# A change to a kernel

A Trainium2 kernel in raw Bass. Each change is traced through the code before it is run; then its result is given, and at the end why.

## The inputs

From the reference program:

~~~python
D_MODEL = 1024
BATCH = 1
SEQ = 128
DEPTH = 1
DEC_BATCH = 1
DEC_SEQ = 512
PAST_LEN = 256
GRID_W = 64
D_MIX = D_MODEL
ML_WIDTH = D_MIX // 2
ML_HEADS = 4
ML_HEAD_DIM = ML_WIDTH // ML_HEADS
ML_CHUNK = 64
HY_WIDTH = D_MIX - ML_WIDTH
HY_ORDER = 2
HY_SHORT_K = 3
HY_EMB = 33
HY_BANDS = (HY_EMB - 1) // 2
HY_FILTER_HIDDEN = 64
HY_MOD_SHIFT = 0.05
N_GROUPS = 4
EXPERTS_PER_GROUP = 4
N_EXPERTS = N_GROUPS * EXPERTS_PER_GROUP
EXPERT_FF = 512
TOP_K_FINE = 2
N_MOD = 6
EPS = 1e-6
ML_QKVO_COLS = 4 * ML_WIDTH
ML_GATE_COLS = 4 * ML_HEADS
HY_COLS = (HY_ORDER + 1) * HY_WIDTH
IN_COLS = ML_QKVO_COLS + ML_GATE_COLS + HY_COLS
kernel_name = "hymba_mlstm_hyena_hmoe_diffusion_step"
~~~

The reference program's inputs, by name, type and shape:

~~~text
x_prompt: float32 [1, 128, 1024]
x_sample: float32 [1, 512, 1024]
state_C: float32 [1, 1, 2, 4, 128, 128]
state_n: float32 [1, 1, 2, 4, 128]
state_m: float32 [1, 1, 2, 4]
c: float32 [1, 1024]
c_ctx: float32 [1024]
w_ada: float32 [1, 1024, 6144]
b_ada: float32 [1, 6144]
g_norm: float32 [1, 4, 1024]
w_in: float32 [1, 1024, 3600]
ml_gate_bias: float32 [1, 4, 4]
ml_head_gain: float32 [1, 512]
hy_conv_w: float32 [1, 3, 1536]
hy_f_w1: float32 [1, 33, 64]
hy_f_b1: float32 [1, 64]
hy_f_w2: float32 [1, 64, 64]
hy_f_b2: float32 [1, 64]
hy_f_w3: float32 [1, 64, 2048]
hy_f_b3: float32 [1, 2048]
hy_decay: float32 [1, 2, 2, 512]
hy_bias: float32 [1, 2, 512]
w_out: float32 [1, 1024, 1024]
w_rc: float32 [1, 1024, 4]
b_rc: float32 [1, 4]
w_rf: float32 [1, 1024, 16]
b_rf: float32 [1, 16]
w_gate: float32 [1, 16, 1024, 512]
w_up: float32 [1, 16, 1024, 512]
w_down: float32 [1, 16, 512, 1024]
~~~

## The kernel

This version passes the check below. Parts that the changes do not touch are left out, as marked.

~~~python
from contextlib import ExitStack
import numpy as np
import concourse.bass as bass
from concourse import mybir
F32 = mybir.dt.float32
I32 = mybir.dt.int32
ALU = mybir.AluOpType
ACT = mybir.ActivationFunctionType
AX_X = mybir.AxisListType.X
P = 128
D = 1024
KD = D // P
CTX, LAT = 128, 512
TOK = CTX + LAT
NT = TOK // P
LT = LAT // P
H, DH = 4, 128
MW = H * DH
NB = MW // P
CH = 512
GATE0 = 4 * MW
HY0 = GATE0 + 4 * H
ORD = 2
FE, FH = 33, 64
GRID = 64
NG, NE, EPG = 4, 16, 4
FF = 512
LANE = 32
UNITS = 2 * H
ROWS = 36
# ... lines 31 to 33 left out
MINGROUPS = 2 * TOK // LANE
EARLY = 8
EPS = 1e-6
WARM = 4
SHIFT = 0.05
# ... lines 39 to 51 stand in the diff
    ang = np.pi * ((t[:, None] * (2 * t[None, :] + 1)) % (4 * CTX)) / (2 * CTX)
    out["dft_c"] = np.concatenate([np.cos(ang), np.sin(ang), np.cos(ang.T) / CTX, np.sin(ang.T) / CTX], axis=1)
    feats, pos = [], []
    bands = np.linspace(1e-4, (FE - 1) // 2 - 1, (FE - 1) // 2, dtype=np.float32)[None, :]
    for n in (CTX, LAT):
        t = np.linspace(0.0, 1.0, n, dtype=np.float32)[:, None]
        w = (2.0 * np.pi * np.arange(n, dtype=np.float32)[:, None] / n).astype(np.float32)
        rows = np.concatenate([t, np.cos(bands * w), -np.sin(bands * w)], axis=1)
        feats.append(rows[split] if n == LAT else rows)
        pos.append(t[split, 0] if n == LAT else t[:, 0])
    out["features"] = np.concatenate(feats, axis=0).T
    cols = np.zeros((P, 8))
    cols[:, 0:NT] = np.concatenate(pos).reshape(NT, P).T
    out["columns"] = cols
    out["ident"] = np.eye(P)
    i = np.arange(P)
    late = np.zeros((P, 4 * P + UNITS * P))
    late[:, 0:P] = np.where(i[:, None] <= i[None, :], 0.0, -BIG)
    late[:, P:2 * P] = np.where(i[:, None] >= i[None, :], 0.0, -BIG)
# ... lines 71 to 75 left out
    small = np.zeros((P, RC))
    small[:, 0:4] = [4, 3, 2, 1]
    small[:, 4:20] = 16 - np.arange(16)
    small[:, 20:20 + GROUPS + 2] = np.arange(GROUPS + 2)
    small[:, RC - NT - 1] = i // LANE
    small[:, RC - NT:RC] = LANES * (np.arange(NT)[None, :] * P + i[:, None])
    out["routing"] = small
    return {k: np.ascontiguousarray(v.astype(np.float32)) for k, v in out.items()}
CONST_NAMES = ["dft_l", "idft_l", "dft_c", "features",
               "columns", "ident", "late", "routing"]
# ... lines 86 to 88 left out
def emit(nc, a, stack):
# ... lines 90 to 93 left out
    ps = stack.enter_context(nc.psum_tensor("banks", [P, 8, 512], F32))
    def area(at, *shape, rows=P):
        n = int(np.prod(shape))
        ap = mem[0:rows, at:at + n]
        if len(shape) == 1:
            return ap
        names = "abcd"[:len(shape)]
        return ap.rearrange("p (" + " ".join(names) + ") -> p " + " ".join(names),
                            **{x: s for x, s in zip(names, shape)})
# ... lines 103 to 107 left out
    dft_l = area(W0, LT, 2, LAT // 2)
    idft_l = area(W0 + 2048, 2, 2, LAT)
    dft_c = area(W0 + 4096, 4, CTX)
    W1 = W0 + 6528
    spec_h = area(W1, ORD, 2, NT, MW)
    W2 = W1 + 10240
    part0 = area(W2, NT, MW)
    part2 = area(W2 + 2560, NT, MW)
    part1t = area(W2 + 5120, NB, TOK)
# ... lines 117 to 123 stand in the diff
    spec_xc = area(W5, 2, MW)
    W6 = W5 + 1280
    assert W6 == 49320
    x_raw = area(W2, NT, D)
    w3e = area(W2 + 5120, 4 * MW, rows=FH + 1)
    neg_decay = area(W3, 4 * MW)
# ... lines 130 to 132 left out
    window = area(W3 + 3968, 2, MW)
    ab = area(W4, 2, NT, MW)
    sq = [area(W4 + 5120, MW), area(W4 + 5632, MW), area(W6, MW), area(W6 + 512, MW)]
    lane_sums = [sq[2], area(W6 + 512, MW, rows=2 * LANE)]
    bias_rows = [area(W3 + 2048, MW, rows=1), area(W3 + 2688, MW, rows=1)]
    ytmp = area(W5, TOK, rows=FH)
    qtmp = area(W5 + 640, TOK, rows=FH)
    hy_bias_row = area(W5, ORD, MW, rows=1)
    norm_rows = [area(W2 + 7168, MW, rows=1), area(W6 + 1024, MW, rows=1)]
# ... lines 142 to 145 left out
    at = W6 + 1536
    sizes = {}
    def small(n, rows=P, shape=None):
        nonlocal at
        ap = area(at, *(shape or (n,)), rows=rows)
        at += n
        assert at <= WORDS
        return ap
    ident = small(128)
    ones = small(128)
    consts = small(8)
    rows1_at = at
# ... lines 158 to 160 left out
    mod = small(96, shape=(48, 2))
    scaleA = small(16, shape=(KD, 2))
    pack = small(64, shape=(4, 2, KD))
# ... lines 164 to 169 left out
    gate_pick = small(2 * ROWS, shape=(2, ROWS))
# ... lines 171 to 178 left out
    decb = small(40, shape=(UNITS, NT))
# ... lines 180 to 182 left out
    wrt = small(160, shape=(KD, 20))
# ... lines 184 to 194 left out
    kT = area(W1 + 2560, H, TOK)
# ... lines 196 to 202 left out
    o_sig = area(W4 + 2580, NT, MW)
    k_tok = area(W1, NT, MW)
# ... lines 205 to 218 left out
    squares = area(W4 + 1024, D)
# ... lines 220 to 222 left out
    h2buf = [area(W0 + 3088, D), area(W4 + 2580 + 2 * MW, D)]
# ... lines 224 to 226 left out
    h2T = area(W4 + 5144, 2, KD, P)
    assert W4 + 5144 + 2048 <= W6
# ... lines 229 to 240 left out
    def rt(*shape):
        n = int(np.prod(shape))
        ap = area(bufr[0], *shape)
# ... lines 244 to 246 left out
    rt_e, rt_d, before = rt(NT, NG), rt(NT), rt(NE, NT + 1)
# ... lines 248 to 257 left out
    max_dram = nc.dram_tensor("running_max", (2, H * TOK), F32, kind="Internal").ap()
    h2_dram = nc.dram_tensor("expert_input", (TOK, D), F32, kind="Internal").ap()
    y_dram = nc.dram_tensor("expert_output", ((GROUPS + 1) * LANE, D), F32, kind="Internal").ap()
    h2_quarters = h2_dram.rearrange("t (q c) -> (t q) c", q=LANES)
    names = """ld_setup ld_mlp ld_w3 ld_hybias ld_dft ld_x ld_late ld_gate ld_state ld_rowctx ld_rowlat
# ... lines 263 to 269 stand in the diff
        h_ready hsq hss hrs yml_ready yt_done yt_read wo_done wo_sq wo_ss wo_rs x2_sq x2_rs h2_ready h2t_done h2t_read
        lg_done rt_v rt_exp pos_done idx_done tiles_ready route_ready
        idx_taken xg_ready gu_done silu_ready act_ready at_t aT_d down_done y_a y_d
        comb_s comb_v comb_rs fin_ready y_final act_chain dve_chain pool_chain""".split()
    S = {n: sem(n) for n in names}
# ... lines 275 to 280 left out
    w_full = [[sem(f"w_full{h}{i}") for i in range(3)] for h in range(3)]
    w_ada_k = a["w_ada"][0].rearrange("(k p) n -> p k n", p=P)
    w_in_k = a["w_in"][0].rearrange("(k p) n -> p k n", p=P)
    w_out_k = a["w_out"][0].rearrange("(k p) n -> p k n", p=P)
# ... lines 285 to 294 stand in the diff
    freed.update({n: ("hy_done", NB * (i + 1)) for i, n in enumerate(HY_AT)})
    freed.update({CHUNK_Q: ("qk_done", NB), CHUNK_Q + 1: ("qk_done", 2 * NB), CHUNK_Q + 2: ("vo_done", NT),
                  CHUNK_Q + 3: ("vo_done", 2 * NT), CHUNK_OUT: ("wo_done", 2 * NT - 1),
                  CHUNK_OUT + 1: ("wo_done", 2 * NT)})
# ... lines 299 to 302 left out
        def link(ins, name=chain):
            count[name] = count.get(name, 0) + 1
            ins.then_inc(S[name], 1)
            eng.wait_ge(S[name], count[name])
            return ins
# ... lines 308 to 311 left out
    tiles_i = area(at + 0, 2 * 17, rows=1).bitcast(I32)
    idx_i = area(at + 34, GROUPS + 2).bitcast(I32)
    slot_i = area(at + 106, 2, NT).bitcast(I32)
    idx_now = [area(at + 116 + i, 1).bitcast(I32) for i in range(2)]
    idx_seen = area(at + 118, 1)
    assert at + 119 <= WORDS, at
    steps = [(0, 0), (1, 0)] + [s for k in range(LT) for s in ((0, 1 + k), (1, LT - k))]
    NSTEP = len(steps)
# ... lines 320 to 325 stand in the diff
    @block.sync
    def _(sp):
        sp.dma_start(ident, a["ident"]).then_inc(S["ld_setup"], 16)
        sp.dma_start(feat, a["features"]).then_inc(S["ld_mlp"], 16)
# ... lines 330 to 336 left out
        sp.dma_start(neg_decay, a["hy_decay"].rearrange("l o s c -> l (o s c)").broadcast_to((P, 4 * MW)))\
            .then_inc(S["ld_w3"], 16)
        for n, src in enumerate(chunks):
            if n >= 3:
                done, count = freed[n - 3]
                sp.wait_ge(S[done], count)
            piece = n in ADA_AT
            sp.dma_start(ada_slot[n % 3] if piece else slot[n % 3], src).then_inc(ring_full[n % 3], 16)
            if n == 1:
                sp.dma_start(dft_l.rearrange("p b h f -> p b (h f)"), a["dft_l"].rearrange("(b p) f -> p b f", p=P))\
                    .then_inc(S["ld_dft"], 16)
                sp.dma_start(dft_c.rearrange("p h t -> p (h t)"), a["dft_c"]).then_inc(S["ld_dft"], 16)
# ... lines 349 to 351 left out
            if n == 8:
                sp.wait_ge(S["ld_dft"], 32)
                sp.dma_start(idft_l.rearrange("p b h t -> p b (h t)"), a["idft_l"].rearrange("(b p) f -> p b f", p=P))\
                    .then_inc(S["ld_dft"], 16)
        def expert(e):
            srcs = (a["w_gate"][0, e].rearrange("(p k) f -> p k f", p=P), a["w_up"][0, e].rearrange("(p k) f -> p k f", p=P),
                    a["w_down"][0, e].rearrange("(k p) d -> p k d", p=P))
            for i, src in enumerate(srcs):
                shape = (FF // P, D) if i == 2 else (KD, FF)
                yield area(set_at[e % 3][i], *shape), src, w_full[e % 3][i]
        for i, (dst, src, full) in enumerate(expert(0)):
            done, count = (freed[CHUNK_Q + 3], ("num_ready", NSTEP), freed[CHUNK_OUT])[i]
            sp.wait_ge(S[done], count)
            sp.dma_start(dst, src).then_inc(full, 16)
        sp.wait_ge(S["wo_done"], 2 * NT)
        for dst, src, full in expert(1):
            sp.dma_start(dst, src).then_inc(full, 16)
        sp.wait_ge(S["h2_ready"], NT)
        for i, (dst, src, full) in enumerate(expert(2)):
            if i == 2:
                sp.wait_ge(h2_stored[0], 16 * 3)
            sp.dma_start(dst, src).then_inc(full, 16)
        sp.wait_ge(S["tiles_ready"], 2)
        for g in range(2):
            sp.dma_start(gr2[:, g, :], row_dram[6 + g:7 + g, :].broadcast_to((P, D))).then_inc(S["ld_gr2"], 16)
        for e in range(3, NE):
            used = sp.value_load(tiles_i[0:1, 15 + e:16 + e], min_val=2, max_val=GROUPS + 1)
            for (dst, src, full), done in zip(expert(e), ("gu_done", "gu_done", "down_done")):
                sp.wait_ge(S[done], used)
                sp.dma_start(dst, src).then_inc(full, 16)
        for t in range(NT):
            sp.wait_ge(S["fin_ready"], t + 1)
            dst = a["out_p"][0] if t == 0 else a["out_s"][0, (t - 1) * P:t * P, :]
            sp.dma_start(dst, fin[t]).then_inc(S["y_final"], 16)
        sp.wait_ge(S["y_final"], 16 * NT)
    @block.gpsimd
    def _(pool):
        link = linker(pool, "pool_chain")
# ... lines 390 to 404 left out
        pool.dma_start(rbias[:, 0:4], a["b_rc"].broadcast_to((P, 4))).then_inc(S["ld_route"], 16)
        pool.dma_start(rbias[:, 4:20], a["b_rf"].broadcast_to((P, 16))).then_inc(S["ld_route"], 16)
# ... lines 407 to 412 left out
        pool.dma_start(area(W6, 1536), a["late"]).then_inc(S["ld_late"], 16)
        pool.wait_ge(S["packT_ready"], 1)
        pool.dma_start(row_dram.rearrange("v (k p) -> (v k) p", p=P), packT).then_inc(S["rows_stored"], 16)
        last = (GROUPS + 1) * LANE
# ... lines 417 to 424 stand in the diff
        pool.dma_start(c_lat[:, :, :, 0:DH], a["state_C"][0, 0].rearrange("r h d e -> d r h e"))\
            .then_inc(S["ld_state"], 16)
        pool.dma_start(c_lat[:, :, :, DH:DH + 1], a["state_n"][0, 0].rearrange("r h (d o) -> d r h o", o=1),
                       allow_slow_non_contiguous=True)\
# ... lines 429 to 434 left out
        for d in range(2):
            if d:
                pool.wait_ge(S["gt_done"], 3)
            pool.dma_start(expo[d].rearrange("p h t j -> p (h t j)"), max_dram[d:d + 1, :].broadcast_to((P, H * TOK)))\
# ... lines 439 to 452 left out
        for i in range(3):
            pool.dma_start(row_ctx[i], row_dram[2 * i:2 * i + 1, :].broadcast_to((P, D))).then_inc(S["ld_rowctx"], 16)
        pool.dma_start(x2[:, 0, :], xp_t).then_inc(S["ld_x2"], 16)
        for i in range(3):
            pool.dma_start(row_lat[i], row_dram[2 * i + 1:2 * i + 2, :].broadcast_to((P, D)))\
# ... lines 458 to 479 left out
        with pool.Fori(1, pairs) as pair:
            for n in range(2):
                gather_rows(2 * pair + 1 + n, n)
# ... lines 483 to 498 left out
    def _(act):
        link = linker(act, "act_chain")
        A = act.activation
        for row, n, src in ((0, 48, a["b_ada"].rearrange("l (k p) -> (l k) p", p=P)),
# ... lines 503 to 505 left out
            act.dma_start(rows1[row:row + n, :], src).then_inc(S["ld_setup"], 16)
# ... lines 507 to 520 left out
        def ada_row(third):
            act.wait_ge(S["ada_done"], 4 * third + 4)
            link(A(ada_rows[third], ps[:, ADA_BANK[third], :], ACT.Copy), "ada_row")
# ... lines 524 to 540 left out
        def spectrum(o, g):
            act.wait_ge(S["filt_done"], 20 * o + 10 + g + 1)
            if g < 8:
                dst = spec_h[:, o, 1 - g // 4, (g % 4) // 2 * 2 + 1, :]
            else:
                dst = spec_h[:, o, 9 - g, NT - 1, :]
            link(A(dst, ps[:, 1 + (20 * o + 10 + g) % 4, :], ACT.Copy), "spec_read")
        win(0)
        for w in range(20):
# ... lines 550 to 553 left out
            if w % 10 == 9:
                act.wait_ge(S["sq_done"], 3 * o + 3)
                for i, rows in enumerate((P, 2 * LANE)):
                    link(A(lane_sums[i], ps[0:rows, 5 + i, :], ACT.Copy), "lanes_read")
# ... lines 558 to 570 left out
            if w == 10:
                ada_row(0)
        act.wait_ge(S["filt_read"], 28)
        ada_row(1)
        act.wait_ge(S["modA_ready"], 1)
        for n in range(0, 10, 2):
            act.wait_ge(S["xt_done"], n + 1)
            bank = 1 + n % 4
            if n == 0:
                for k in range(4):
                    link(A(hT[:, k, 0:CTX], ps[:, bank, k * P:(k + 1) * P], ACT.Identity,
                           scale=scaleA[:, k, 0:1], bias=mod[:, k, 0:1]), "xt_a" if k == 3 else "act_chain")
            else:
                k = n - 2
                link(A(hT[:, k, CTX:TOK], ps[:, bank, :], ACT.Identity, scale=scaleA[:, k, 1:2],
                       bias=mod[:, k, 1:2]), "xt_a")
        def taps(n):
            part, blk = ((2, 0, 1)[n // 4], n % 4)
            act.wait_ge(S["hy_done"], n + 1)
            if part != 2:
                act.wait_ge(S["taps_ready"], 2)
            if n >= 2:
                act.wait_ge(S["tp_done"], min(n - 1, 8))
            u = part1t[:, blk, :] if part == 1 else ubuf[:, n % 2, :]
            w = tap(part, blk, 1)
            b = 1 + 2 * (n % 2)
            link(A(u[:, CTX:TOK], ps[:, b, :], ACT.Copy, scale=w[0]))
            link(A(u[:, 0:CTX], ps[:, b + 1, 0:CTX], ACT.Copy, scale=w[1]), "conv_a")
        def untranspose(n):
            blk = n % 4
            dst = part2 if n < 4 else part0
# ... lines 602 to 620 stand in the diff
                act.wait_ge(S["qk_done"], NB * which + n + 1)
                b = 1 + 2 * (n % 2)
                s = DH ** -0.5 if which else 1.0
                link(A(dst[:, n, CTX:TOK], ps[:, b, :], ACT.Copy, scale=s))
# ... lines 625 to 642 stand in the diff
        def values(n):
            act.wait_ge(S["vo_done"], n + 1)
            link(A(v_aug[:, n, :, 0:DH], ps[:, 1 + n % 4, :].rearrange("p (h e) -> p h e", h=H), ACT.Copy), "vo_read")
        def out_gate(j):
            act.wait_ge(S["vo_done"], NT + j + 1)
# ... lines 648 to 666 left out
        for n, (t0, t1) in enumerate(((0, 3), (3, 5))):
            act.wait_ge(S["gt_done"], n + 2)
            src = ps[:, 5 + n, 0:(t1 - t0) * 4 * ROWS].rearrange("p (t q r) -> p t q r", q=4, r=ROWS)
            link(A(qcols[:, t0:t1, 0, :], src[:, :, 0, :], ACT.Copy))
            link(A(qcols[:, t0:t1, 1:4:2, :], src[:, :, 1:4:2, :], ACT.Exp))
            link(A(qfloor[:, t0:t1, :], src[:, :, 2, :], ACT.Exp), "qc_read")
        act.wait_ge(S["dec_done"], 1)
        link(A(decb, ps[:, 7, 0:UNITS * NT].rearrange("p (u t) -> p u t", t=NT), ACT.Copy), "qc_read")
# ... lines 675 to 678 left out
        for i in range(NSTEP):
# ... lines 680 to 682 left out
            if t:
                act.wait_ge(S["inter_done"], i - 1)
                for h in range(H):
                    b, c = half4(h)
                    link(A(num[t][:, H * d + h, :], ps[:, 4 + b, c:c + DH + 1], ACT.Copy,
# ... lines 688 to 771 left out
    def _(dve):
        link = linker(dve, "dve_chain")
        TT, TS, STT, CP = dve.tensor_tensor, dve.tensor_scalar, dve.scalar_tensor_tensor, dve.tensor_copy
# ... lines 775 to 800 left out
        for o in range(ORD):
            for w in range(10):
# ... lines 803 to 805 left out
                link(STT(ab[:, s, t, :], window[:, w % 2, :], SHIFT, ps[:, 1 + n % 4, :], ALU.add, ALU.mult),
# ... lines 807 to 810 left out
            def bias_rows_in():
# ... lines 812 to 815 left out
                for i, t in enumerate((1, 0)):
                    link(TT(ab[0:1, 0, t, :], ab[0:1, 0, t, :], bias_rows[i], ALU.add),
                         "dve_chain" if t else "ab_ready")
            for g in (1, 3, 5, 7):
# ... lines 820 to 828 left out
                part, blk = 1 - g // 4, (g % 4) // 2 * 2
                dve.wait_ge(S["filt_done"], n + 1)
                dve.wait_ge(S["spec_read"], 6 * o + g // 2 + 1)
                first, second = spec_h[:, o, part, blk + 1, :], ps[:, 1 + n % 4, :]
                link(TT(spec_h[:, o, part, blk, :], first, second, ALU.add))
                link(TT(first, second, first, ALU.subtract), "filt_read")
            dve.wait_ge(S["norm_cols"], o + 1)
            link(dve.reciprocal(inv_norm, ps[:, 6, 0:2 * NB].rearrange("p (i b) -> p i b", i=2)))
            taps = colsT[:, 80:116].rearrange("p (j b) -> p j b", j=3)[:, :, o * NB:(o + 1) * NB]
            for i in range(2):
                link(TT(gate_taps[:, o, i], taps, inv_norm[:, i, :].unsqueeze(1).broadcast_to((P, 3, NB)), ALU.mult),
                     "taps_ready" if i else "dve_chain")
        for t in range(3, NT):
            link(TS(x_raw[:, t, :], x_raw[:, t, :], xrs[:, t:t + 1], None, ALU.mult), "xn_ready")
        def ada_columns(third):
            dve.wait_ge(S["ada_t"], third + 1)
            lo = 16 * third
            src = ps[:, ADA_BANK[third], :].rearrange("p (b j q) -> p j b q", b=4, j=4)[:, :, :, 0:2]
            bias = colsT[:, lo:lo + 16].rearrange("p (j b) -> p j b", j=4).unsqueeze(3).broadcast_to((P, 4, 4, 2))
            return link(TT(mod[:, lo:lo + 16, :].rearrange("p (j b) g -> p j b g", j=4), src, bias, ALU.add),
                        "mod_ready")
        ada_columns(0)
        link(STT(scaleA, mod[:, 8:16, :], 1.0, colsT[:, 48:56].unsqueeze(2).broadcast_to((P, 8, 2)),
                 ALU.add, ALU.mult), "modA_ready")
        for n in range(1, 10, 2):
            dve.wait_ge(S["xt_done"], n + 1)
            bank = 1 + n % 4
            if n == 1:
                for k in range(4, 8):
                    link(TS(hT[:, k, 0:CTX], ps[:, bank, (k - 4) * P:(k - 3) * P], scaleA[:, k, 0:1],
                            mod[:, k, 0:1], ALU.mult, ALU.add), "xt_d" if k == 7 else "dve_chain")
            else:
# ... lines 861 to 867 stand in the diff
            b = 1 + 2 * (n % 2)
            ul = u[:, CTX:TOK].rearrange("p (r x) -> p r x", x=GRID)
            pl = ps[:, b, :].rearrange("p (r x) -> p r x", x=GRID)
            uc, pc = u[:, 0:CTX], ps[:, b + 1, 0:CTX]
            w0, w2 = tap(part, blk, 0), tap(part, blk, 2)
            link(STT(ul[:, :, 1:], pl[:, :, :-1], w0[0], ul[:, :, 1:], ALU.mult, ALU.add))
# ... lines 874 to 912 stand in the diff
            link(TT(p[1], xs, hs, ALU.mult))
            link(TT(p[2], xs, hc, ALU.mult))
# ... lines 915 to 921 stand in the diff
            return colsT[:, 48 + 8 * i:56 + 8 * i].unsqueeze(1).broadcast_to((P, 2, KD))
        def modv(i):
            return mod[:, 8 * i:8 * i + 8, :].rearrange("p k g -> p g k")
        link(TT(pack[:, 0], modv(2), gain(1), ALU.mult))
        link(STT(pack[:, 1], modv(4), 1.0, gain(2), ALU.add, ALU.mult))
        link(CP(pack[:, 2], modv(3)))
        link(TT(pack[:, 3], modv(5), gain(3), ALU.mult), "modB_ready")
        for t in range(NT):
# ... lines 930 to 942 stand in the diff
        dve.wait_ge(S["gt_done"], 1)
        for i, dst in enumerate((g_in, g_f)):
            link(TS(dst[:, CTX:TOK], ps[0:ROWS, 5 + i, :], gbias[:, i:i + 1], None, ALU.add))
            link(TS(dst[:, 0:CTX], ps[0:ROWS, 0, i * P:(i + 1) * P], gbias[:, i:i + 1], None, ALU.add),
                 "gt_read" if i else "dve_chain")
        link(STT(g_t, g_f, -1.0, g_f, ALU.mult, ALU.max), "row_a")
# ... lines 949 to 953 left out
        link(STT(g_f, g_f, 0.0, g_t, ALU.min, ALU.subtract))
        def scans(dst, op0, init_l, init_c, coef, src, op1):
            for r, turn in ((0, 1), (32, -1)):
                for lo, hi, init in ((0, CTX, init_c), (CTX, TOK, init_l)):
                    def cut(x):
                        y = x[r:r + H, lo:hi]
                        return y if turn == 1 else y[:, ::-1]
                    start = init if type(init) is float else init[r:r + H, :]
                    link(dve.tensor_tensor_scan(cut(dst), cut(coef), cut(src), start, op0, op1))
        scans(g_b, ALU.mult, 0.0, 0.0, g_q[:, 0, :], g_f, ALU.add)
        link(TT(g_in, g_in, g_b, ALU.subtract))
# ... lines 965 to 969 left out
        link(CP(mprev[0:H, 2:NT], g_m[0:H, CTX + P - 1:TOK - 1:P]))
# ... lines 971 to 976 left out
        link(TT(tiled[1], g_nm.rearrange("p (t j) -> p t j", j=P), mprev.unsqueeze(2).broadcast_to((ROWS, NT, P)),
                ALU.add))
        link(TT(g_q[:, 2, :], g_nm, g_b, ALU.subtract))
        link(TT(tiled[3], g_in.rearrange("p (t j) -> p t j", j=P), mend.unsqueeze(2).broadcast_to((ROWS, NT, P)),
                ALU.subtract))
        link(TT(mnew[0:H, 0:1], g_b[0:H, CTX - 1:CTX], g_m[0:H, CTX - 1:CTX], ALU.add))
        link(TT(mnew[32:ROWS, 1:2], g_b[32:ROWS, 0:1], g_m[32:ROWS, 0:1], ALU.add))
        link(TT(dec, mprev, mend, ALU.subtract), "m_ready")
        dve.wait_ge(S["iv_done"], 10)
        link(dve.memset(v_aug[:, :, :, DH:DH + 1], 1.0))
        dve.wait_ge(S["ld_route"], 80)
        for g, scaled in enumerate((wrt_ctx, wrt_lat)):
            link(TT(scaled, wrt, pack[:, 1, g, :].unsqueeze(2).broadcast_to((P, KD, 20)), ALU.mult))
            link(TT(shifted[:, g], wrt, pack[:, 2, g, :].unsqueeze(2).broadcast_to((P, KD, 20)), ALU.mult))
            link(dve.tensor_reduce(shift_sums[:, g, :], shifted[:, g].rearrange("p k n -> p n k"), AX_X, ALU.add),
                 "consts_ready" if g else "dve_chain")
        dve.wait_ge(S["ld_late"], 16)
        for d in range(2):
            dve.wait_ge(ld_max[d], 16)
            rows = expo[d].rearrange("p h t j -> p (h t) j")
            link(TT(rows, rows, mask[:, d, :].unsqueeze(1).broadcast_to((P, H * NT, P)), ALU.add), "e_ready")
        def keys(i):
# ... lines 999 to 1001 left out
            link(TT(kw[:, i % 2], k_tok[:, t, :].rearrange("p (h d) -> p h d", h=H),
# ... lines 1003 to 1030 left out
        for g, (t0, t1) in enumerate(((0, 1), (1, NT))):
            shape = (P, t1 - t0, 20)
# ... lines 1033 to 1035 left out
        for i in range(NSTEP):
# ... lines 1037 to 1047 left out
            src = ps[:, 2:4, 0:2 * (DH + 1)]
# ... lines 1049 to 1073 left out
        def residual(j):
# ... lines 1075 to 1086 left out
            for c in range(2):
                half = slice(c * CH, (c + 1) * CH)
# ... lines 1089 to 1127 left out
        nt_f, odd, pair = rt(NE), rt(1), rt(1)
# ... lines 1129 to 1189 left out
        def gather_parts(lo, hi, done):
            dve.wait_ge(S["idx_done"], done)
            link(CP(parts[:, lo:hi], ps[:, 6, lo:hi]), "rt_v")
        def row_indices(lo, hi, done):
            dve.wait_ge(S["idx_done"], done)
# ... lines 1195 to 1259 left out
    def _(pe):
        M = pe.matmul
        pe.wait_ge(S["ld_setup"], 112)
        pe.transpose(ps[:, 0, 0:120], rows1, ident[0:120, 0:120]).then_inc(S["setup_t"], 1)
        pe.transpose(ps[:, 7, 0:16], rows2, ident[0:16, 0:16]).then_inc(S["setup_t"], 1)
        pe.wait_ge(S["ld_mlp"], 80)
        for layer, (w, x) in enumerate(((w1sb, feat), (w2sb, hid1))):
# ... lines 1267 to 1269 left out
            M(ps[0:FH, 2 + 2 * layer, 0:CTX], w, x[:, 0:CTX], start=True, stop=True).then_inc(S["mlp_done"], 1)
# ... lines 1271 to 1276 left out
        def ada_piece(n):
            wait_chunk(ADA_AT[n])
            w, third = ada_slot[ADA_AT[n] % 3], n // 4
            if n == 8:
                pe.wait_ge(S["mod_ready"], 1)
            for half in range(2):
                k = 2 * (n % 4) + half
                for lane in range(4):
                    mm = M(ps[32 * lane:32 * lane + 32, ADA_BANK[third], :], cpad[:, k, :],
                           w[:, half, lane * CH:(lane + 1) * CH], start=k == 0, stop=k == KD - 1)
            mm.then_inc(S["ada_done"], 1)
# ... lines 1288 to 1292 left out
        def ada_turn(third):
            pe.wait_ge(S["ada_row"], third + 1)
            for b in range(4):
                mm = pe.transpose(ps[:, ADA_BANK[third], b * P:(b + 1) * P], ada_rows[third][:, b * P:(b + 1) * P], ident)
            mm.then_inc(S["ada_t"], 1)
# ... lines 1298 to 1308 left out
        def sum_squares(o, batch):
            w0, w1 = ((0, 2), (2, 6), (6, 10))[batch]
            pe.wait_ge(S["sq_ready"], 10 * o + w1)
            if o:
                pe.wait_ge(S["norm_sqrt"], 2 * o)
                pe.wait_ge(S["taps_ready"], o)
# ... lines 1315 to 1319 left out
        for o in range(ORD):
            for w in range(10):
# ... lines 1322 to 1328 left out
                if w in piece:
                    ada_piece(4 * o + piece.index(w))
# ... lines 1331 to 1333 left out
            for g in range(10):
                n = 20 * o + 10 + g
                b, part = filter_bank(n), 1 - g // 4
                if g == 5:
                    pe.wait_ge(S["ab_ready"], o + 1)
                if g >= 8:
                    mm = M(ps[:, b, :], dft_c[:, 9 - g, :], ab[:, 9 - g, 0, :], start=True, stop=True)
                else:
                    f, odd = (g % 4) // 2 * P, (1 - g % 2) if part == 0 else g % 2
                    for i in range(2):
                        tb = 2 * odd + i
                        mm = M(ps[:, b, :], dft_l[:, tb, part, f:f + P], ab[:, part, 1 + tb, :], start=i == 0, stop=i == 1)
# ... lines 1346 to 1351 left out
                if o and g == 4:
                    ada_turn(0)
                    ada_piece(7)
                if g == 7:
                    pe.wait_ge(S["norm_sqrt"], 2 * o + 2)
                    for i in range(2):
                        for blk in range(NB):
                            c = i * NB + blk
# ... lines 1360 to 1365 left out
        for n in range(10):
            b = 1 + n % 4
            if n >= 4:
                pe.wait_ge(S["xt_d" if n % 2 else "xt_a"], (n - 4) // 2 + 1)
            for q in range(4):
                t, k = (0, 4 * n + q) if n < 2 else (1 + q, n - 2)
                mm = pe.transpose(ps[:, b, q * P:(q + 1) * P], x_raw[:, t, k * P:(k + 1) * P], ident)
            mm.then_inc(S["xt_done"], 1)
        pe.wait_ge(S["xt_a"], 5)
        pe.wait_ge(S["xt_d"], 5)
        def channel_groups(w, blk, b, done, used=None):
            for k in range(KD):
                lhs = w[:, k, blk * P:(blk + 1) * P]
                M(ps[:, b, :], lhs, hT[:, k, CTX:TOK], start=k == 0, stop=k == KD - 1)
                mm = M(ps[:, b + 1, 0:CTX], lhs, hT[:, k, 0:CTX], start=k == 0, stop=k == KD - 1)
            mm.then_inc(S[done], 1)
        def to_tokens(n):
            pe.wait_ge(S["conv_d"], n + 1)
            if n >= 1:
# ... lines 1385 to 1434 stand in the diff
        project_qk(0)
        pe.wait_ge(S["ld_dft"], 48)
        pe.wait_ge(S["modB_ready"], 1)
        pe.transpose(ps[0:64, 0, 0:P], pack.rearrange("p v g k -> p (v g k)"), ident).then_inc(S["pack_t"], 1)
# ... lines 1439 to 1451 stand in the diff
        pe.wait_ge(S["qk_read"], NB)
# ... lines 1453 to 1470 stand in the diff
                           start=False, stop=True)
            mm.then_inc(S["iv_done"], 1)
        pe.wait_ge(S["ld_gate"], 112)
        for b, lo, hi in ((7, CTX, TOK), (0, 0, CTX)):
            for step in range(KD // LANES):
                for lane in range(LANES):
                    k = lane * (KD // LANES) + step
# ... lines 1478 to 1490 stand in the diff
        for i in range(2):
            M(ps[0:ROWS, 5 + i, :], gate_pick[:, i, :], gate_parts[:, CTX:TOK], start=True, stop=True)
            mm = M(ps[0:ROWS, 0, i * P:(i + 1) * P], gate_pick[:, i, :], gate_parts[:, 0:CTX], start=True, stop=True)
        mm.then_inc(S["gt_done"], 1)
        pe.wait_ge(S["qk_read"], 2 * NB + NT)
        def value_group(n):
            w = wait_chunk(CHUNK_Q + 2)
# ... lines 1498 to 1502 left out
        def out_gate_half(i):
            w, t, first = wait_chunk(CHUNK_Q + 3), out_tiles[i // 2], i % 2 == 0
# ... lines 1505 to 1514 left out
        for n, (t0, t1) in enumerate(((0, 3), (3, 5))):
            for t in range(t0, t1):
                for q in range(4):
                    c = ((t - t0) * 4 + q) * ROWS
                    mm = pe.transpose(ps[:, 5 + n, c:c + ROWS], g_q[:, q, t * P:(t + 1) * P], ident[0:ROWS, 0:ROWS])
# ... lines 1520 to 1529 left out
        def scores(k):
# ... lines 1531 to 1533 left out
            for h in range(H):
                mm = M(ps[:, 0, h * P:(h + 1) * P], kT[:, h, t * P:(t + 1) * P], qT[:, h, t * P:(t + 1) * P],
# ... lines 1536 to 1574 left out
        def out_hyena(j):
# ... lines 1576 to 1578 left out
            for c in range(2):
                w = wait_chunk(CHUNK_OUT + c)
# ... lines 1581 to 1648 left out
        def row_numbers(hot, lo, ready):
# ... lines 1650 to 1656 left out
            M(ps[:, 3, lo:lo + hot.shape[2]], fold, parts[:, lo:lo + hot.shape[2]], start=True, stop=True)                .then_inc(S["idx_done"], 1)
# ... lines 1658 to 1684 left out
        def turn_act(i):
            pe.wait_ge(S["act_ready"], i + 1)
            pe.wait_ge(S["aT_d"], i)
            pe.transpose(ps[:, 4, 0:P], uact, ident).then_inc(S["at_t"], 1)
# ... lines 1689 to 1722 left out
    for name, shape in _OUTS:
# ... lines 1724 to 1727 left out
~~~

## The check

Each version is built for the chip and then run in the instruction-level simulator with its race detector on. The run must end, and the outputs must be finite and agree with the reference within bounds. A version can fail by a data race, a semaphore race, a deadlock, NaN or inf, wrong values, a read of memory that it has not written, or a refusal by the build. The simulator fills memory that was never written with NaN and refuses most reads of bytes that still belong to an earlier tile.

## Change 1, to the kernel above

~~~diff
--- before.py
+++ after.py
@@ -39,13 +39,15 @@
 BIG = 1e30
 MAGIC = 12582912.0
 RC = 20 + GROUPS + 2 + 1 + NT
+RESIDUE = (0, 2, 1, 3)
 TWO_PI_HI = 6.28125
 TWO_PI_LO = float(2 * np.pi - 6.28125)
 PI = 3.1415925
 def shape_constants():
     out = {}
-    split = np.concatenate([np.arange(0, LAT, 2), np.arange(1, LAT, 2)])
-    ang = np.pi * ((split[:, None] * (2 * np.arange(LAT // 2)[None, :] + 1)) % (4 * LAT)) / (2 * LAT)
+    split = np.concatenate([np.arange(r, LAT, 4) for r in RESIDUE])
+    freq = np.concatenate([np.arange(P), np.arange(2 * P - 1, P - 1, -1)])
+    ang = np.pi * ((split[:, None] * (2 * freq[None, :] + 1)) % (4 * LAT)) / (2 * LAT)
     out["dft_l"] = np.concatenate([np.cos(ang), np.sin(ang)], axis=1)
     out["idft_l"] = np.concatenate([np.cos(ang.T), np.sin(ang.T)], axis=1) / LAT
     t = np.arange(CTX)
@@ -117,7 +119,7 @@
     W3 = W2 + 7680
     hT = area(W3, KD, TOK)
     W4 = W3 + 5160
-    spec_x = area(W4, 2, LT, MW)
+    spec_x = area(W4, 8, MW)
     prod = area(W4 + 4096, 4, MW)
     W5 = W4 + 6144
     ubuf = area(W5, 2, TOK)
@@ -263,7 +265,7 @@
         ld_x2 ld_route ld_gr2 rows_stored y_zeroed out_stored  all_stored
         ada_done ada_row ada_t mod_ready setup_t cols_ready cvec_ready mlp_done arg_ready hid_ready ones_ready x_sq x_rstd xn_ready
         win_ready filt_done filt_read spec_read sq_ready sq_done lanes_read norm_done norm_sqrt norm_cols comb_done ab_ready modA_ready modB_ready
-        xt_done xt_a xt_d hy_done taps_ready conv_a conv_d tp_done tp_read fw_done fe_read fo_read mul_done iv_done iv_read
+        xt_done xt_a xt_d hy_done taps_ready conv_a conv_d tp_done tp_read fw_done fe_read mul_done iv_done iv_read
         pack_t packT_ready qk_done qk_read kt_done gate_done gate_read gt_done gt_read row_a row_ready m_ready
         qrow_ready qc_read dec_done vo_done vo_read consts_ready
         e_ready w_ready s_done p_ready kw_ready inter_done inter_read intra_done num_ready upd_done st_ready
@@ -285,10 +287,10 @@
     ada = [w_ada_k[:, 2 * (i % 4):2 * (i % 4) + 2, (i // 4) * 4 * CH:(i // 4 + 1) * 4 * CH] for i in range(12)]
     hyc = [w_in_k[:, :, HY0 + i * CH:HY0 + (i + 1) * CH] for i in range(3)]
     qkvo = [w_in_k[:, :, i * CH:(i + 1) * CH] for i in range(4)]
-    chunks = (ada[0:8] + [hyc[2], ada[8], hyc[0], ada[9], hyc[1], ada[10], ada[11]] + qkvo
+    chunks = (ada[0:10] + [hyc[2], hyc[0], ada[10], hyc[1], ada[11]] + qkvo
               + [w_out_k[:, :, 0:CH], w_out_k[:, :, CH:D]])
-    ADA_AT = [0, 1, 2, 3, 4, 5, 6, 7, 9, 11, 13, 14]
-    HY_AT, CHUNK_Q, CHUNK_OUT = [8, 10, 12], 15, 19
+    ADA_AT = [0, 1, 2, 3, 4, 5, 6, 7, 8, 9, 12, 14]
+    HY_AT, CHUNK_Q, CHUNK_OUT = [10, 11, 13], 15, 19
     NCHUNK = len(chunks)
     ADA_BANK = (0, 7, 0)
     freed = {n: ("ada_done", i + 1) for i, n in enumerate(ADA_AT)}
@@ -320,6 +322,9 @@
     LAST_UPD = NSTEP - 2
     score_tiles = [0, 1, 4, 2, 3]
     out_tiles = [0, 3, 2, 4, 1]
+    CLASS_AT = [(0, 0), (2, 1), (2, 0), (0, 1), (1, 0), (3, 1), (3, 0), (1, 1)]
+    SUM_AT = [(0, 7), (4, 3), (2, 1), (6, 5)]
+    HALF_AT = [((0, 3), (4, 7)), ((2, 1), (5, 6))]
     def weighted(d, t):
         return 2 * score_tiles.index(t) + d + 1
     block = stack.enter_context(nc.Block())
@@ -417,8 +422,7 @@
         pool.dma_start(y_dram[last - KD * P:last, :].rearrange("(p t) (k c) -> p (t k) c", p=P, c=P),
                        zeros.unsqueeze(1).broadcast_to((P, KD * KD, P))).then_inc(S["y_zeroed"], 16)
         pool.wait_ge(S["iv_read"], 5)
-        pool.wait_ge(S["fe_read"], 12)
-        pool.wait_ge(S["fo_read"], 8)
+        pool.wait_ge(S["fe_read"], 20)
         link(pool.memset(wgate, 0.0))
         pool.dma_start(wgate[:, :, 0:4 * H], w_in_k[:, :, GATE0:GATE0 + 4 * H]).then_inc(S["ld_gate"], 16)
         pool.wait_ge(S["iv_read"], 10)
@@ -602,19 +606,19 @@
             act.wait_ge(S["tp_done"], n + 1)
             link(A(dst[:, 1:NT, blk * P:(blk + 1) * P], ps[:, 5, :].rearrange("p (t c) -> p t c", c=P), ACT.Copy))
             link(A(dst[:, 0, blk * P:(blk + 1) * P], ps[:, 6, 0:P], ACT.Copy), "tp_read")
-        for n in range(12):
+        for n in range(9):
             taps(n)
-            if 1 <= n <= 8:
+            if n:
                 untranspose(n - 1)
         def spectra(o):
-            for g in (0, 2, 4, 6, 8, 9):
+            for g in range(10):
                 act.wait_ge(S["fw_done"], 10 * o + g + 1)
                 if g == 0 and o == 1:
                     act.wait_ge(S["iv_done"], 5)
                 if g == 0:
                     act.wait_ge(S["ada_t"], 3)
-                dst = spec_x[:, g // 2 % 2, g // 4 * 2 + 1, :] if g < 8 else spec_xc[:, g % 2, :]
-                link(A(dst, ps[:, 1 + g % 4, :], ACT.Copy), "fe_read")
+                dst = spec_x[:, g, :] if g < 8 else spec_xc[:, g - 8, :]
+                link(A(dst, ps[:, 1 + (g + 2) % 4, :], ACT.Copy), "fe_read")
         def project_qk(which):
             dst = (qT, kT)[which]
             for n in range(NB):
@@ -625,18 +629,20 @@
                 link(A(dst[:, n, 0:CTX], ps[:, b + 1, 0:CTX], ACT.Copy, scale=s), "qk_read")
         ada_row(2)
         spectra(0)
+        for n in range(9, 12):
+            taps(n)
         project_qk(0)
         act.wait_ge(S["modB_ready"], 1)
         act.wait_ge(S["pack_t"], 1)
         link(A(packT, ps[0:64, 0, 0:P], ACT.Copy), "packT_ready")
         spectra(1)
         project_qk(1)
+        for t in range(NT):
+            act.wait_ge(S["kt_done"], t + 1)
+            link(A(k_tok[:, t, :], ps[:, 1 + t % 4, :], ACT.Copy), "qk_read")
         act.wait_ge(S["gate_done"], 1)
         link(A(gate_parts[:, CTX:TOK], ps[:, 7, :], ACT.Copy))
         link(A(gate_parts[:, 0:CTX], ps[:, 0, 0:CTX], ACT.Copy), "gate_read")
-        for t in range(NT):
-            act.wait_ge(S["kt_done"], t + 1)
-            link(A(k_tok[:, t, :], ps[:, 1 + t % 4, :], ACT.Copy), "qk_read")
         act.wait_ge(S["row_a"], 1)
         link(A(g_t, g_t, ACT.Exp, scale=-1.0))
         link(A(g_t, g_t, ACT.Ln, bias=1.0), "row_ready")
@@ -861,7 +867,7 @@
                 k = n - 2
                 link(TS(hT[:, k, CTX:TOK], ps[:, bank, :], scaleA[:, k, 1:2], mod[:, k, 1:2],
                         ALU.mult, ALU.add), "xt_d")
-        for n in range(12):
+        def short_conv(n):
             part, blk = ((2, 0, 1)[n // 4], n % 4)
             dve.wait_ge(S["conv_a"], n + 1)
             u = part1t[:, blk, :] if part == 1 else ubuf[:, n % 2, :]
@@ -874,39 +880,43 @@
             link(STT(ul[:, :, :-1], pl[:, :, 1:], w2[0], ul[:, :, :-1], ALU.mult, ALU.add))
             link(STT(uc[:, 1:], pc[:, :-1], w0[1], uc[:, 1:], ALU.mult, ALU.add))
             link(STT(uc[:, :-1], pc[:, 1:], w2[1], uc[:, :-1], ALU.mult, ALU.add), "conv_d")
-        def products(o):
+        X = spec_x
+        def butterfly(a, b, done="dve_chain"):
+            link(TT(a, a, b, ALU.add))
+            link(STT(b, b, -2.0, a, ALU.mult, ALU.add), done)
+        def spectrum_of(o):
+            dve.wait_ge(S["fe_read"], 10 * o + 8)
+            butterfly(X[:, 0:4, :], X[:, 4:8, :])
+            butterfly(X[:, 0:2, :], X[:, 2:4, :])
+            butterfly(X[:, 4:8:2, :], X[:, 5:8:2, :])
+        def pair(o, part, lo, shape):
+            h = spec_h[:, o, part, lo:lo + 2, :]
+            return h.unsqueeze(2).broadcast_to((P,) + shape) if len(shape) == 3 else h
+        def low_products(o):
+            x, t = (v[:, 0:4, :].rearrange("p (m c) w -> p m c w", c=2) for v in (X, prod))
             dve.wait_ge(S["spec_read"], 6 * o + 6)
+            link(TT(t, x, pair(o, 0, 0, (2, 2, MW)), ALU.mult))
+            link(TT(x, x, pair(o, 1, 0, (2, 2, MW)), ALU.mult))
+            link(TT(t[:, :, 0, :], t[:, :, 0, :], x[:, :, 1, :], ALU.add))
+            link(TT(t[:, :, 1, :], t[:, :, 1, :], x[:, :, 0, :], ALU.subtract))
+            link(TT(X[:, 0:2, :], prod[:, 0:2, :], prod[:, 2:4, :], ALU.add))
+            link(TT(X[:, 2:4, :], prod[:, 0:2, :], prod[:, 2:4, :], ALU.subtract))
+        def high_products(o):
+            c, r = X[:, 4:6, :], X[:, 7:5:-1, :]
+            hc, hs = pair(o, 0, 2, (2, MW)), pair(o, 1, 2, (2, MW))
+            link(TT(prod[:, 0:2, :], c, hc, ALU.mult))
+            link(TT(prod[:, 2:4, :], r, hc, ALU.mult))
+            link(TT(c, c, hs, ALU.mult))
+            link(TT(r, r, hs, ALU.mult))
+        def high_sums(done):
+            c, r = X[:, 4:6, :], X[:, 7:5:-1, :]
+            link(TT(prod[:, 0:2, :], prod[:, 0:2, :], r, ALU.add))
+            link(TT(prod[:, 2:4, :], prod[:, 2:4, :], c, ALU.subtract))
+            link(TT(X[:, 4:8:2, :], prod[:, 0:4:2, :], prod[:, 1:4:2, :], ALU.add))
+            link(TT(X[:, 5:8:2, :], prod[:, 0:4:2, :], prod[:, 1:4:2, :], ALU.subtract), done)
+        def context_products(o):
             p = [prod[:, i, :] for i in range(4)]
-            for fb in range(2):
-                at, mirror = spec_x[:, :, 2 * fb, :], spec_x[:, :, 2 * fb + 1, :]
-                for part in range(2):
-                    g = 4 * fb + 2 * part + 1
-                    dve.wait_ge(S["fw_done"], 10 * o + g + 1)
-                    dve.wait_ge(S["fe_read"], 6 * o + 2 * fb + part + 1)
-                    even, odd = mirror[:, part, :], ps[:, 1 + g % 4, :]
-                    link(TT(at[:, part, :], even, odd, ALU.add))
-                    link(TT(even, odd, even, ALU.subtract) if part else TT(even, even, odd, ALU.subtract), "fo_read")
-            for fb in range(2):
-                at, mirror = spec_x[:, :, 2 * fb, :], spec_x[:, :, 2 * fb + 1, :]
-                hc, hs = spec_h[:, o, 0, 2 * fb, :], spec_h[:, o, 1, 2 * fb, :]
-                link(TT(p[0], at[:, 0, :], hc, ALU.mult))
-                link(TT(p[1], at[:, 1, :], hs, ALU.mult))
-                link(TT(p[0], p[0], p[1], ALU.add))
-                link(TT(p[2], at[:, 1, :], hc, ALU.mult))
-                link(TT(p[3], at[:, 0, :], hs, ALU.mult))
-                link(TT(p[2], p[2], p[3], ALU.subtract))
-                hc, hs = spec_h[:, o, 0, 2 * fb + 1, :], spec_h[:, o, 1, 2 * fb + 1, :]
-                link(TT(p[1], mirror[:, 0, :], hc, ALU.mult))
-                link(TT(p[3], mirror[:, 1, :], hs, ALU.mult))
-                link(TT(p[1], p[1], p[3], ALU.add))
-                link(TT(p[3], mirror[:, 1, :], hc, ALU.mult))
-                link(TT(mirror[:, 0, :], mirror[:, 0, :], hs, ALU.mult))
-                link(TT(p[3], p[3], mirror[:, 0, :], ALU.subtract))
-                link(TT(at[:, 0, :], p[0], p[1], ALU.add))
-                link(TT(at[:, 1, :], p[2], p[3], ALU.subtract))
-                link(TT(mirror[:, 0, :], p[0], p[1], ALU.subtract))
-                link(TT(mirror[:, 1, :], p[2], p[3], ALU.add), "mul_done")
-            dve.wait_ge(S["fe_read"], 6 * o + 6)
+            dve.wait_ge(S["fe_read"], 10 * o + 10)
             xc, xs = spec_xc[:, 0, :], spec_xc[:, 1, :]
             hc, hs = spec_h[:, o, 0, NT - 1, :], spec_h[:, o, 1, NT - 1, :]
             link(TT(p[0], xc, hc, ALU.mult))
@@ -915,7 +925,17 @@
             link(TT(p[3], xc, hs, ALU.mult))
             link(TT(xc, p[0], p[1], ALU.add))
             link(TT(xs, p[2], p[3], ALU.subtract), "mul_done")
-        products(0)
+        for n in range(9):
+            short_conv(n)
+        spectrum_of(0)
+        short_conv(9)
+        low_products(0)
+        short_conv(10)
+        high_products(0)
+        short_conv(11)
+        high_sums("dve_chain")
+        butterfly(X[:, 0:4, :], X[:, 4:8, :], "mul_done")
+        context_products(0)
         ada_columns(1)
         ada_columns(2)
         def gain(i):
@@ -930,13 +950,17 @@
             tile = t + 1 if t < LT else 0
             dve.wait_ge(S["iv_done"], t + 1)
             link(TT(part0[:, tile, :], part0[:, tile, :], ps[:, 5 + t % 2, :], ALU.mult), "iv_read")
-        products(1)
+        spectrum_of(1)
+        low_products(1)
+        high_products(1)
+        high_sums("mul_done")
+        context_products(1)
         for n in range(5):
             dve.wait_ge(S["iv_done"], NT + n + 1)
             src = ps[:, 5 + (NT + n) % 2, :]
             if n < NB:
-                gate = part1t[:, n, CTX:TOK].rearrange("p (x r) -> p x r", r=2)
-                link(TT(gate, gate, src.rearrange("p (r x) -> p x r", r=2), ALU.mult), "iv_read")
+                gate = part1t[:, n, CTX:TOK].rearrange("p (x a b) -> p x a b", a=2, b=2)
+                link(TT(gate, gate, src.rearrange("p (b a x) -> p x a b", a=2, b=2), ALU.mult), "iv_read")
             else:
                 link(TT(part1t[:, :, 0:CTX], part1t[:, :, 0:CTX], src.rearrange("p (c t) -> p c t", t=CTX), ALU.mult),
                      "iv_read")
@@ -1385,50 +1409,54 @@
                 pe.wait_ge(S["tp_read"], n)
             u = ubuf[:, n % 2, :]
             for t in range(LT):
-                lo = CTX + t // 2 + t % 2 * 2 * P
-                pe.transpose(ps[:, 5, t * P:(t + 1) * P], u[:, lo:lo + 2 * P - 1:2], ident)
+                pe.transpose(ps[:, 5, t * P:(t + 1) * P], u[:, CTX + RESIDUE[t]:TOK:4], ident)
             pe.transpose(ps[:, 6, 0:P], u[:, 0:CTX], ident).then_inc(S["tp_done"], 1)
-        for n in range(12):
+        def hyena_group(n):
             w = wait_chunk(HY_AT[n // 4])
             if n >= 2:
                 pe.wait_ge(S["conv_d"], n - 1)
             channel_groups(w, n % 4, 1 + 2 * (n % 2), "hy_done")
-            if 1 <= n <= 8:
+        def forward(o):
+            z = part0 if o else part2
+            for g in range(10):
+                if o == 0 and g < 4:
+                    pe.wait_ge(S["conv_d"], 8 + g // 2)
+                if g >= 4:
+                    pe.wait_ge(S["fe_read"], 10 * o + g - 3)
+                b = 1 + (g + 2) % 4
+                if g < 8:
+                    tb, part = CLASS_AT[g]
+                    mm = M(ps[:, b, :], dft_l[:, tb, part, 0:P], z[:, 1 + tb, :], start=True, stop=True)
+                else:
+                    mm = M(ps[:, b, :], dft_c[:, g - 8, :], z[:, 0, :], start=True, stop=True)
+                mm.then_inc(S["fw_done"], 1)
+        ada_piece(8)
+        ada_piece(9)
+        for n in range(9):
+            hyena_group(n)
+            if n:
                 to_tokens(n - 1)
             if n == 0:
                 ada_turn(1)
-            if n % 4 == 3:
-                ada_piece(8 + n // 4)
+            if n == 3:
+                ada_piece(10)
         ada_piece(11)
-        def forward(o):
-            z = part0 if o else part2
-            for g in range(10):
-                if g in (4, 6, 8):
-                    pe.wait_ge(S["fe_read"], 6 * o + (g - 4) // 2 + 1)
-                if g in (5, 7, 9):
-                    pe.wait_ge(S["fo_read"], 4 * o + (g - 5) // 2 + 1)
-                b = 1 + g % 4
-                if g < 8:
-                    part, f = g // 2 % 2, g // 4 * P
-                    for i in range(2):
-                        tb = 2 * (g % 2) + i
-                        mm = M(ps[:, b, :], dft_l[:, tb, part, f:f + P], z[:, 1 + tb, :], start=i == 0, stop=i == 1)
-                else:
-                    mm = M(ps[:, b, :], dft_c[:, g - 8, :], z[:, 0, :], start=True, stop=True)
-                mm.then_inc(S["fw_done"], 1)
+        pe.wait_ge(S["tp_read"], 8)
+        forward(0)
+        ada_turn(2)
+        for n in range(9, 12):
+            pe.wait_ge(S["fe_read"], 10)
+            hyena_group(n)
         def inverse_bank(n):
             if n >= 2:
                 pe.wait_ge(S["iv_read"], n - 1)
             return 5 + n % 2
-        pe.wait_ge(S["conv_d"], 12)
-        pe.wait_ge(S["tp_read"], 8)
-        ada_turn(2)
-        forward(0)
         def project_qk(which):
             w = wait_chunk(CHUNK_Q + which)
-            pe.wait_ge(S["fe_read"], 6 + 6 * which)
-            pe.wait_ge(S["fo_read"], 4 + 4 * which)
+            pe.wait_ge(S["fe_read"], 10 + 10 * which)
             for n in range(NB):
+                if n < 2:
+                    pe.wait_ge(S["conv_d"], 11 + n)
                 if n >= 2:
                     pe.wait_ge(S["qk_read"], NB * which + n - 1)
                 channel_groups(w, n, 1 + 2 * (n % 2), "qk_done")
@@ -1439,13 +1467,12 @@
         for t in range(NT):
             b = inverse_bank(t)
             if t < LT:
-                for fb in range(2):
-                    pe.wait_ge(S["mul_done"], fb + 1)
-                    for part in range(2):
-                        mm = M(ps[:, b, :], idft_l[:, fb, part, t * P:(t + 1) * P], spec_x[:, part, 2 * fb + t // 2, :],
-                               start=fb == 0 and part == 0, stop=fb == 1 and part == 1)
+                pe.wait_ge(S["mul_done"], 1)
+                for part in range(2):
+                    mm = M(ps[:, b, :], idft_l[:, 0, part, t * P:(t + 1) * P], spec_x[:, SUM_AT[t][part], :],
+                           start=part == 0, stop=part == 1)
             else:
-                pe.wait_ge(S["mul_done"], 3)
+                pe.wait_ge(S["mul_done"], 2)
                 M(ps[:, b, :], dft_c[:, 2, :], spec_xc[:, 0, :], start=True, stop=False)
                 mm = M(ps[:, b, :], dft_c[:, 3, :], spec_xc[:, 1, :], start=False, stop=True)
             mm.then_inc(S["iv_done"], 1)
@@ -1453,18 +1480,25 @@
         pe.wait_ge(S["iv_read"], NT)
         forward(1)
         project_qk(1)
+        pe.wait_ge(S["qk_read"], 2 * NB)
+        for t in range(NT):
+            if t >= 4:
+                pe.wait_ge(S["qk_read"], 2 * NB + t - 3)
+            for h in range(H):
+                mm = pe.transpose(ps[:, 1 + t % 4, h * P:(h + 1) * P], kT[:, h, t * P:(t + 1) * P], ident)
+            mm.then_inc(S["kt_done"], 1)
         for n in range(5):
             b = inverse_bank(NT + n)
             if n < NB:
                 for r in range(2):
                     half = slice(r * LAT // 2, (r + 1) * LAT // 2)
+                    pe.wait_ge(S["mul_done"], 3)
                     for fb in range(2):
-                        pe.wait_ge(S["mul_done"], 4 + fb)
                         for part in range(2):
-                            mm = M(ps[:, b, half], spec_x[:, part, 2 * fb + r, n * P:(n + 1) * P],
+                            mm = M(ps[:, b, half], spec_x[:, HALF_AT[r][fb][part], n * P:(n + 1) * P],
                                    idft_l[:, fb, part, half], start=fb == 0 and part == 0, stop=fb == 1 and part == 1)
             else:
-                pe.wait_ge(S["mul_done"], 6)
+                pe.wait_ge(S["mul_done"], 4)
                 for c in range(NB):
                     M(ps[:, b, c * P:(c + 1) * P], spec_xc[:, 0, c * P:(c + 1) * P], dft_c[:, 2, :], start=True, stop=False)
                     mm = M(ps[:, b, c * P:(c + 1) * P], spec_xc[:, 1, c * P:(c + 1) * P], dft_c[:, 3, :],
@@ -1478,13 +1512,6 @@
                     mm = M(ps[lane * LANE:(lane + 1) * LANE, b, 0:hi - lo], wgate[:, k, :], hT[:, k, lo:hi],
                            start=step == 0, stop=step == KD // LANES - 1)
         mm.then_inc(S["gate_done"], 1)
-        pe.wait_ge(S["qk_read"], 2 * NB)
-        for t in range(NT):
-            if t >= 4:
-                pe.wait_ge(S["qk_read"], 2 * NB + t - 3)
-            for h in range(H):
-                mm = pe.transpose(ps[:, 1 + t % 4, h * P:(h + 1) * P], kT[:, h, t * P:(t + 1) * P], ident)
-            mm.then_inc(S["kt_done"], 1)
         pe.wait_ge(S["gate_read"], 1)
         pe.wait_ge(S["packT_ready"], 1)
         pe.wait_ge(S["iv_read"], 10)
~~~

### Trace

1. The hunks in order.
 - `RESIDUE`, `split`, `freq`: time blocks by residue 0, 2, 1, 3 mod 4; second half of the frequency columns is reversed; touches `dft_l`, `idft_l`, `features`, `columns`.
 - `spec_x` becomes [P, 8, MW], the same 4096 words as 2·4·512.
 - Semaphore `fo_read` is removed.
 - `chunks`, `ADA_AT`, `HY_AT`: order of the three-slot weight ring.
 - Tables `CLASS_AT`, `SUM_AT`, `HALF_AT`.
 - Pool: waits for `fe_read` 20 instead of 12 plus `fo_read` 8.
 - ACT: taps 0..8 first, `spectra` copies all ten groups with bank 1+(g+2)%4, taps 9..11 after `spectra(0)`, `kt_done` copies before the gate copies.
 - DVE: `short_conv`, butterflies, new products, `mul_done` counts 1 to 4, gating with a 4-D view.
 - PE: strided transposes, `hyena_group`, `forward` moved ahead of groups 9..11 and ahead of `ada_turn(2)`, new inverses, k transposes moved earlier.

2. Filter tables. Does the unchanged filter code still get evens and odds? It uses `tb = 2 * odd + i`; blocks 0, 1 hold residues 0, 2 and blocks 2, 3 hold 1, 3. Columns 128+j hold frequency 255-j, so `spec_h` blocks are j, 511-j, 255-j, 256+j. Row 0 of block 0 is still time 0 for the bias row. Closed.

3. Forward algebra. `CLASS_AT` gives X = C0, S1, C1, S0, C2, S3, C3, S2. `butterfly` leaves a+b and then -2b+(a+b) = a-b. After the first two calls X0..X3 are C(j), S(j), C(511-j), S(511-j), the last being odd minus even as the sine mirror requires. After the third, X4 = C0-C2+S1-S3 = C(255-j), X5 = C(256+j), X6 = C1-C3+S0-S2 = S(256+j), X7 = S(255-j). `X[:, 7:5:-1, :]` is X7, X6, matching `spec_h` blocks 2, 3. Closed.

4. Inverse algebra. For order 0, residue 0 needs cosine X0+X4 and sine X3-X7, after the last butterfly slots 0 and 7: `SUM_AT[0] = (0, 7)`. Residue 2 gives (4, 3), residue 1 (2, 1), residue 3 (6, 5); all agree. For order 1, even times need (0, 3) on frequency block 0 and (4, 7) on block 1; odd times need (2, 1) and (5, 6). `HALF_AT` agrees. In the gating, time 4x+2a+b pairs with source block 2b+a, and `RESIDUE[2b+a] = 2a+b`. The view has three free dimensions in PSUM; VectorE may read one PSUM input, and only one is given. Closed.

5. Ring. Order is ada 0..9 at 0..9, hyena at 10, 11, 13, ada 10 at 12, ada 11 at 14. Chunk 12 needs chunk 9 freed (`ada_done` 10), reached before hyena group 0. Chunk 13 needs `hy_done` 4, chunk 14 needs `hy_done` 8. PE uses chunk 12 after group 3, 11 for groups 4..7, 13 for group 8, 14 in `ada_piece(11)`. Each load condition is met before the use, so the ring does not block. `ada_piece(8)` waits `mod_ready` 1, which DVE gives through `ada_columns(0)` before its last transposed copies; PE has already passed `xt_d` 5. Closed.

6. Banks at the start of `forward(0)`. g = 0, 1 use banks 3, 4, last used by group 7; `pe.wait_ge(S["conv_d"], 8 + g // 2)` gives 8. g = 2, 3 use banks 1, 2 of group 8 and wait for 9. g = 4 reuses bank 3 and waits `fe_read` 1; g = 9 reuses bank 4 and waits 6. The reads are covered.

7. The loops to group 8. PE runs `to_tokens(0..7)`; ACT runs `taps(0..8)` and `untranspose(0..7)`. `taps(8)` waits `tp_done` 7, given by `to_tokens(6)` during PE's n = 7. DVE's `short_conv(8)` needs `conv_a` 9. `tp_read` reaches 8 after `untranspose(7)`, so PE passes `pe.wait_ge(S["tp_read"], 8)`. `ada_piece(11)` precedes it and brings `ada_done` to 12, so ACT passes the wait in `ada_row(2)` and raises `ada_row` to 3.

8. Is ACT then free to copy the first spectrum? Its order is `ada_row(2)`, `spectra(0)`. At g = 0:
 `act.wait_ge(S["fw_done"], 10 * o + g + 1)` needs 1, which PE's first group gives.
 `act.wait_ge(S["ada_t"], 3)` then follows, outside the `o == 1` condition and kept as context.
 The increment is `mm.then_inc(S["ada_t"], 1)` in `ada_turn`, one per call. Calls: `ada_turn(0)` in the filter loop, `ada_turn(1)` after hyena group 0, `ada_turn(2)`. The third value needs the third call; DVE's `dve.wait_ge(S["ada_t"], third + 1)` uses the same numbering.

9. Where is `ada_turn(2)` on PE? The old lines were `ada_turn(2)` and then `forward(0)`. The new lines are `pe.wait_ge(S["tp_read"], 8)`, `forward(0)`, `ada_turn(2)`. Inside `forward(0)`, g = 0..3 issue and `fw_done` reaches 4. At g = 4 PE executes `pe.wait_ge(S["fe_read"], 10 * o + g - 3)`, a wait for 1. `fe_read` is raised only by the copy in `spectra`, which comes after the `ada_t` wait.

10. Can anything break the circle? ACT stands at `ada_t` 3 with value 2; PE stands at `fe_read` 1 with value 0, and the transposes that would raise `ada_t` lie behind that wait in PE's own stream. Four free banks give slack for four groups only. DVE, after `short_conv(8)`, waits in `spectrum_of(0)` for `fe_read` 8. Pool and SP increment neither semaphore in the printed lines, and SP eventually waits for `hy_done` 12, which also lies behind PE. The Trainium skill (the architecture overview) says each engine has its own instruction stream and they synchronize only through semaphores, so no later PE call can pass the blocked wait. The circle is certain on every schedule.

11. Remaining places. Groups 9..11 on PE wait `fe_read` 10, while ACT runs taps 9 only after `spectra(0)`; this order would agree once past the block. `mul_done` counts 1, 2 for order 0 and 3, 4 for order 1 match PE's waits. Pool's `fe_read` 20 equals two orders of ten. The k transposes follow `qk_read` 8 and use banks 1..4, apart from the inverse banks 5 and 6. No second fault appears.

12. Weighing. The arithmetic, ring and bank reuse hold. The swap of `forward(0)` and `ada_turn(2)` against ACT's unchanged `ada_t` 3 wait closes a circle between PE and ACT before the first spectrum copy. No earlier race was found, so the forecast is a deadlock.

Verdict before the run: it deadlocks (chance of passing: 3 in 100).

### Result

The version deadlocked.

~~~text
DeadlockException: Deadlock detected!
simulate(): machine quiescent with 44 timeline(s) still parked — deadlock:
  core 0 I-1910: parked on SemWait { wait: SyncWait { sync_type: semaphore, id: 156, ant_name: Some("fe_read"), wait_mode: sem_ge_imm, wait_value: Some(8), wait_reg: None }, receive_overhead_ns: 7 }
  core 0 I-3456: parked on SemWait { wait: SyncWait { sync_type: semaphore, id: 156, ant_name: Some("fe_read"), wait_mode: sem_ge_imm, wait_value: Some(1), wait_reg: None }, receive_overhead_ns: 29 }
[cut]
~~~

## Trying a fix

Steps 8 to 10 already found this fault: `I-3456` is PE inside `forward(0)` at `fe_read` 1, `I-1910` is DVE in `spectrum_of(0)` at `fe_read` 8; the list is cut before ACT's `ada_t` wait for 3. The repair must supply `ada_turn(2)` before that PE wait; ACT's wait likely guards `ada_rows` storage and stays.

~~~diff
--- before.py
+++ after.py
@@ -1443,6 +1443,6 @@
         ada_piece(11)
         pe.wait_ge(S["tp_read"], 8)
+        ada_turn(2)
         forward(0)
-        ada_turn(2)
         for n in range(9, 12):
             pe.wait_ge(S["fe_read"], 10)
~~~

`ada_piece(11)` precedes the moved call, so ACT raises `ada_row` to 3 and PE can issue the third turn without any spectrum copy. `ada_t` then reaches 3 and `fe_read` can rise. Bank 0 is not among the banks of `forward(0)`, and `mod_ready` 1 was awaited in `ada_piece(8)`. The risk left is a hidden fault in the new products, the left-out storage overlaps or the reordered groups 9 to 11; the counts recounted there agree. Chance of passing: 88 in 100.

The patched version passed the check.

The run confirms that moving `ada_turn(2)` is enough for the check; the patched version was not run on a chip. The patch cures the fault and keeps the change's new transforms. It gives up only the issue of the first four groups of `forward(0)` ahead of the third turn. The call could also stand inside `forward(0)`, before the wait at g = 4 of order 0. That ACT's wait guards `ada_rows` storage is a guess at left-out lines.

## Why change 1 failed

The rule comes from the code: where a consumer waits for a semaphore before it frees a bank, and only the producer's own stream raises that semaphore, the raise must stand ahead of the producer's wait for that bank. Before the change, `ada_turn(2)` stood before `forward(0)`, so ACT's unchanged wait was met before the first spectrum copy. A chip would hang as well: the Trainium skill (the hang guide) names an unsatisfiable set of semaphore waits as a cause of hangs.

The trace in hindsight. The cause was right. Steps 8 to 10 decided it, and step 10 also placed DVE at the other printed wait. The patched version keeps the class tables, butterflies, ring order and bank waits of the change, so its pass settles the doubts of steps 2 to 6 and 11 for the check's inputs, and settles nothing about a chip. No second fault showed.

To carry over. When a block of work that waits for another engine is moved ahead of a call on the same engine, list the semaphores that call raises and check whether the engine that must answer the block's waits needs one of them first, directly or through a third engine. Free banks avoid the cycle only if the block needs no more banks than are free; with more groups than that, as here, they only delay it.
